# A change to a kernel

A Trainium2 kernel in raw Bass. Each change is traced through the code before it is run; then its result is given, and at the end why.

## The inputs

From the reference program:

~~~python
D_MODEL = 1024
BATCH = 1
SEQ = 256
DEPTH = 1
GDN_HEADS = 8
GDN_HEAD_DIM = 128
GDN_WIDTH = GDN_HEADS * GDN_HEAD_DIM
SSD_HEADS = 16
SSD_HEAD_DIM = 64
SSD_WIDTH = SSD_HEADS * SSD_HEAD_DIM
SSD_GROUPS = 2
SSD_STATE = 128
BC_WIDTH = SSD_GROUPS * SSD_STATE
MIX_WIDTH = GDN_WIDTH + SSD_WIDTH
CONV_K = 7
CHUNK = 64
N_EXPERTS = 16
EXPERT_FF = 512
EC_FACTOR = 2
EPS = 1e-6
DT_MIN = 1e-3
DT_MAX = 0.1
CONV_CH = 3 * GDN_WIDTH + SSD_WIDTH + 2 * BC_WIDTH
GATE_CH = GDN_WIDTH + SSD_WIDTH
SCALAR_CH = 4 * GDN_HEADS + 2 * SSD_HEADS
PROJ_OUT = CONV_CH + GATE_CH + SCALAR_CH
F32 = jnp.float32
DEPTH_2 = 2
BLOCK = 128
NEG = -1e30
MLA_HEADS = 8
MLA_Q_RANK = 256
MLA_KV_RANK = 128
MLA_NOPE = 64
MLA_ROPE = 32
MLA_V = 64
MLA_WIDTH = MLA_HEADS * MLA_V
ROPE_THETA = 10000.0
SWA_HEADS = 8
SWA_KV_HEADS = 2
SWA_GROUP = SWA_HEADS // SWA_KV_HEADS
SWA_HEAD_DIM = 64
SWA_WINDOW = 128
SWA_WIDTH = SWA_HEADS * SWA_HEAD_DIM
SWA_KV_WIDTH = SWA_KV_HEADS * SWA_HEAD_DIM
N_BRANCH = 3
def setup_inputs(seed=0):
    out = dict(first_inputs(seed))
    for name, value in second_inputs(seed + 1).items():
        if name != "x":
            out[name + "_2"] = value
    return out
def setup_inputs(seed=0):
    import zlib
    import numpy as np
    out = dict(_drawn_inputs(seed))
    spreads = {}
    factors = {'conv_b': 3.408,
     'gdn_norm_w': 4.728,
     'ssd_D': 5.606,
     'ssd_norm_w': 3.967,
     'norm2_w': 3.921,
     'b_ada_2': 2.773,
     'g_q_2': 8.0,
     'g_kv_2': 3.103,
     'sink_2': 28.578,
     'lam_k1_2': 8.0,
     'lam_k2_2': 19.842,
     'lam_q2_2': 2.817,
     'g_sub_2': 3.165}
    for name, (base, spread) in spreads.items():
        noise = np.random.default_rng([zlib.crc32(name.encode()), seed]).standard_normal(out[name].shape)
        drawn = base * np.exp(spread * noise) if base else spread * noise
        out[name] = __import__('jax').numpy.asarray(drawn.astype(out[name].dtype))
    for name, factor in factors.items():
        out[name] = (out[name] * factor).astype(out[name].dtype)
    return out
~~~

## The kernel

This version passes the check below. Parts that the changes do not touch are left out, as marked.

~~~python
import math
from contextlib import ExitStack
import concourse.bass as bass
from concourse import mybir
import numpy as np
P = 128
F32 = mybir.dt.float32
F32R = mybir.dt.float32r
ALU = mybir.AluOpType
ACT = mybir.ActivationFunctionType
AX_X = mybir.AxisListType.X
EPS = 1e-6
T = 256
TT = T // P
D = 1024
# ... lines 16 to 30 left out
NE, CAP, FF = 16, 32, 512
EG = P // CAP
L2 = 2
HM, NOPE, ROPE, VM = 8, 64, 32, 64
QK_M = NOPE + ROPE
HS, KVS, DS = 8, 2, 64
# ... lines 37 to 54 left out
V_GQ = V_GPRE + L2 * DK
V_GKV = V_GQ + L2 * 2
V_BADA = V_CB + CT
MODS = 3 * DK
V_GSUB = V_BADA + L2 * MODS
V_C = V_GSUB + L2
class Steps:
    def __init__(self, sem, names):
        self.sem, self.names, self.n = sem, names.split(), 0
    def at(self, name, r=0):
        return r * len(self.names) + self.names.index(name) + 1
    def one(self, name):
        due = self.names[self.n % len(self.names)]
        assert due == name, (due, name)
        self.n += 1
        return 1
# ... lines 71 to 93 left out
def constants_attention():
    pos = np.arange(T, dtype=np.float32)
    inv = np.float32(10000.0) ** (-np.arange(0, ROPE, 2, dtype=np.float32) / np.float32(ROPE))
    ang = (pos[:, None] * inv[None, :]).astype(np.float32)
    cs = np.concatenate([np.cos(ang), np.sin(ang)], 1).astype(np.float32)
    cs = cs.reshape(TT, P, ROPE).transpose(1, 0, 2).reshape(P, TT * ROPE)
# ... lines 100 to 104 left out
    far[:HS, :RELS] = np.where(np.abs(rel) <= WINDOW, 0, NEG)
    return np.concatenate([cs, ex, hot, far], 1).astype(np.float32)
LAM_INIT = [0.8 - 0.6 * math.exp(-0.3 * l) for l in range(L2)]
# ... lines 108 to 112 left out
def stream_plan():
    plan = [("w_in", 0, 0, DK, n * COLW, COLW) for n in range((CONV_CH + GATE_CH) // COLW)]
    for l in range(L2):
        plan += [("w_ada_2", l, 0, DK, n * COLW, COLW) for n in range(3 * D // COLW)]
    for k in range(0, MT, DK):
        plan += [("w_out", 0, k, DK, half * COLW, COLW) for half in range(2)]
    for g in range(NE // EG):
        for e in range(g * EG, (g + 1) * EG, 2):
            plan += [(w, (e, e + 1), k, DK // 2, 0, FF) for w, k in pair_order(e)]
        for e in range(g * EG, (g + 1) * EG, 2):
            plan += [("w_down", (e, e + 1), k, FF // P // 2, 0, D) for k in (0, FF // P // 2)]
    for l in range(L2):
        for b in range(3):
            section = [("w_in_2", l, 0, DK, c0, n) for c0, n in SECTIONS[b]]
            plan += section if b == 0 else section[1:]
            gate = [("w_in_2", l, 0, DK, GATES0 + b * D + c * COLW, COLW) for c in range(2)]
# ... lines 129 to 132 left out
            plan.append((("w_o_mla_2", "w_o_swa_2", "w_o_diff_2")[b], l, 0, BRANCH // P, 0, D))
# ... lines 134 to 136 left out
SECTIONS = [[(0, 512), (512, 416)], [(928, 512), (1440, 256), (1696, 512)],
            [(2208, 512), (2720, 512), (3232, 512), (3744, 512)]]
GATES0 = 4256
def hybrid_kernel(nc, A, out, scratch):
    plan = stream_plan()
    parts_of = [(n, i, -(-k * w // HI)) for n, (name, _, _, k, _, w) in enumerate(plan) if name in SPLIT
                for i in range(-(-k * w // HI))]
    n1, n2 = (next(n for n, block in enumerate(plan) if block[0] == name) for name in ("w_gate", "w_in_2"))
    slot = [n % 2 if n < n1 else RING if n == n1 + 5 else (n - n1 + (2 if n < n1 + 5 else 1)) % RING if n < n2 else (n - n2) % (RING - 1) for n in range(len(plan))]
    slot = [{4: 0, 0: 4}.get(s, s) if n1 <= n < n2 else s for n, s in enumerate(slot)]
    ctx = ExitStack()
    with ctx:
        def sem(name):
            return ctx.enter_context(nc.semaphore(name))
        def sb(name, *dims, where=None):
            return (where or ctx).enter_context(nc.sbuf_tensor(name, [P, *dims], F32))
        def twin(name, *dims, where=None):
            with ExitStack() as first:
                a = sb(name, *dims, where=first)
            return a, (where or ctx).enter_context(nc.sbuf_tensor(name + "_r", [P, *dims], F32R))
        bank = [ctx.enter_context(nc.psum_tensor(f"bank{i}", [P, 512], F32)) for i in range(8)]
# ... lines 158 to 165 left out
        xres = sb("xres", TT, D)
# ... lines 167 to 171 left out
        modc = sb("modc", L2 * MODS)
        g_sub = sb("g_sub", L2)
        one32 = sb("one32", 1)
        w_r = sb("w_r", DK, 2 * NE)
# ... lines 176 to 244 left out
        rot = sb("rot", TT, ROPE, where=post)
        g_post = sb("g_post", L2, D, where=post)
        bias = sb("bias", HS + HD, BIAS_W, where=post)
        ring += (bias[:].rearrange("p h n -> p (h n)"),)
        s_col = sb("s_col", L2, DK, where=post)
        sink = sb("sink", L2, HS, where=post)
        nlam = sb("nlam", L2, where=post)
        with ExitStack() as st:
# ... lines 253 to 259 left out
            affT = sb("affT", T, where=st)
# ... lines 261 to 331 left out
        def parts(block):
            name, i, k0, nk, c0, n = block
            if isinstance(i, tuple):
                return [A[name][0, e].rearrange("(p k) n -> p (k n)", p=P)[:, k0 * n:(k0 + nk) * n] for e in i]
            return [A[name][i].rearrange("(k p) n -> p k n", p=P)[:, k0:k0 + nk, c0:c0 + n]]
        def arrived(n):
            return 16 * sum(len(parts(plan[m])) for m in range(n + 1) if slot[m] == slot[n])
        def block_free(n):
            if plan[n][0] in SPLIT:
                return hi_read, max(h for h, part in enumerate(parts_of) if part[0] == n) + 1
# ... lines 342 to 345 left out
        for h, (n, i, m) in enumerate(parts_of):
# ... lines 347 to 353 left out
            hi_home.append((home, home_of.get(home)))
            home_of[home] = h
        homes = dict(w0=w_hi_r[0][:], w1=w_hi_r[1][:], q0=hq_r[:, 0, :], q1=hq_r[:, 1, :], g=hg_r[:], p=hp_r[:])
        def part_views(h):
            n, i, m = parts_of[h]
            nk, w = plan[n][3], plan[n][5]
            return [v[slot[n]][:, 0:nk * w].rearrange("p (k n) -> p k n", k=nk)[:, :, i * w // m:(i + 1) * w // m]
# ... lines 361 to 363 left out
        act_chain, dve_chain, pool_chain = sem("act_chain"), sem("dve_chain"), sem("pool_chain")
        front_pe = Steps(sem("front_pe"), "cols x0 x1 x2 x3 scal cs rows")
        front_act = Steps(sem("front_act"), "rms n0 n1 n2 n3 n4 n5 n6 n7 beta lnd eg ed")
# ... lines 367 to 396 left out
        ssd_arg_pe, ssd_exp = Steps(sem("ssd_arg_pe"), "unit"), Steps(sem("ssd_exp"), "unit")
# ... lines 398 to 409 left out
        ADA = [(0, None, 1), (2, 3, 4), (5, 6, 7), (8, 9, 10)]
# ... lines 411 to 421 left out
        n_out = next(n for n, block in enumerate(plan) if block[0] == "w_out")
        def wo_piece(q):
            n, at = n_out + q // 4, q % 4 * HI // 2
            return [v[slot[n]][:, at:at + HI // 2].rearrange("p (k n) -> p k n", k=2) for v in (ring, ring_r)] + [wo_home[q % 4]]
        out_pe = Steps(sem("out_pe"), "q")
        out_dve = Steps(sem("out_dve"), "q")
        load_moe, load_att, load_router, load_bias = sem("load_moe"), sem("load_att"), sem("load_router"), sem("load_bias")
        N_MOE, N_ATT, N_BIAS = 1, 1 + 2 + 4, 2
        pre_pe = Steps(sem("pre_pe"), "table b0 b1 b2 b3 b4 b5 b6 b7 b8 b9 b10 b11 g0 g1 g2 g3")
        pre_act = Steps(sem("pre_act"), "lam b0 b1 b2 b3 b4 b5 b6 b7 b8 b9 b10 b11")
        pre_dve = Steps(sem("pre_dve"), "table lam mod g0 g1 g2 g3")
        table_out, table_in, load_flip = sem("table_out"), sem("table_in"), sem("load_flip")
        rt_act = Steps(sem("rt_act"), "n0 n1 n2 rms exp hi0 hi1 affT")
        rt_dve = Steps(sem("rt_dve"), "same n3 sums max aff mask posn sel selw")
        rt_pe = Steps(sem("rt_pe"), "x0 x1 x2 x3 sums logits affT posn")
        rt_pool = Steps(sem("rt_pool"), "lo0 lo1")
        gat_pe = Steps(sem("gat_pe"), "k")
        gat_act = Steps(sem("gat_act"), "k")
        sw_pe = Steps(sem("sw_pe"), "bank")
        sw_dve = Steps(sem("sw_dve"), "bank")
        cmb_bank = [bank[i] for i in (6, 3, 7, 0)]
        ex_pe = Steps(sem("ex_pe"), "gate up hT y0 y1")
# ... lines 444 to 448 left out
        ln_act = Steps(sem("ln_act"), "n0 n1 n2 n3")
# ... lines 450 to 454 left out
        mp_act = Steps(sem("mp_act"), "rms c0 c1")
# ... lines 456 to 466 left out
        w2_pe = Steps(sem("w2_pe"), "q")
        w2_act = Steps(sem("w2_act"), "half0 rms0 half1 rms1")
        w2_dve = Steps(sem("w2_dve"), "x0 x1")
        w2_u = Steps(sem("w2_u"), "u00 u01 u10 u11")
        swapped, x_done = sem("swapped"), sem("x_done")
        def proj_jobs(b):
# ... lines 473 to 475 left out
            if b == 0:
                return [[("nat", 0, 512, t, [(cqkv[:, t, :], 0, 416, ACT.Copy, 1.0), (zb[:, t, 0:96], 416, 512, ACT.Silu, 1.0)]),
                         ("nat", 0, 416, t, [(zb[:, t, 96:512], 0, 416, ACT.Silu, 1.0)])] for t in range(TT)]
            if b == 1:
                return [[("T", i * 256, 256, None, [(flat(qbT[:, 2 * i:2 * i + 2, :]), 0, 512, ACT.Copy, DS ** -0.5)])
                         for i in range(2)],
                        [("T", 0, 128, None, [(kbT[:, 0, :], 0, 256, ACT.Copy, 1.0)]),
                         ("both", 0, 256, None, [(vb[:, t, :], 256 * t + 128, 256 * t + 256, ACT.Copy, 1.0) for t in range(TT)])],
                        [("nat", 0, 512, t, [(zb[:, t, :], 0, 512, ACT.Silu, 1.0)]) for t in range(TT)]]
            return [[("T", i * 256, 256, None, [(flat(dst[:, 2 * i:2 * i + 2, :]), 0, 512, ACT.Copy, s)]) for i in range(2)]
                    for dst, s in ((qcT, DD ** -0.5), (kcT, 1.0))] + \
                   [[("nat", 0, 512, t, [(vc[:, t, :], 0, 512, ACT.Copy, 1.0)]) for t in range(TT)]]
# ... lines 488 to 493 left out
        pj_before = [l * (4 + 8 + 6 + 6) for l in range(L2)]
# ... lines 495 to 510 left out
        def _(sp):
            sp.dma_start(xres[:], A["x"][0].rearrange("(t p) d -> p t d", p=P)).then_inc(load_x, 16)
            sp.dma_start(eye[:], A["tri"][:, 0, :]).then_inc(load_eye, 16)
            for i, (name, at, lo, n) in enumerate(ROW_LOADS):
                sp.dma_start(rows[at % P:at % P + n, at // P, :], A[name + "_rows"][lo:lo + n, :]).then_inc(load_rows, 16)
            sp.dma_start(wscal[:], A["w_in"][0].rearrange("(k p) n -> p k n", p=P)[:, :, PROJ - SCAL:PROJ]
                         ).then_inc(load_small, 16)
            for dst, name in ((brow, "dtb"), (arow, "alog"), (drow, "ssd_D")):
                lo = 0
                for part in (A[name] if isinstance(A[name], list) else [A[name]]):
                    n = part.shape[-1]
                    sp.dma_start(dst[:, lo:lo + n], part.to_broadcast([P, n])).then_inc(load_small, 16)
                    lo += n
            for n, (name, _, _, nk, _, w) in enumerate(plan):
                if slot[n] in slot[:n]:
                    sp.wait_ge(*block_free(max(m for m in range(n) if slot[m] == slot[n])))
                if n == n1:
                    sp.wait_ge(mix_ssd.sem, 1)
                if n >= n1 and slot[n] == RING - 1 and RING - 1 not in slot[n1:n]:
                    sp.wait_ge(out_pe.sem, 4)
                for i, src in enumerate(parts(plan[n])):
                    dst = ring[slot[n]][:, i * nk * w:(i + 1) * nk * w]
                    if not isinstance(plan[n][1], tuple):
                        dst = dst.rearrange("p (k n) -> p k n", k=nk)
                    sp.dma_start(dst, src).then_inc(landed[slot[n]], 16)
                if n == 0:
                    sp.dma_start(tri[:], A["tri"]).then_inc(load_tri, 16)
                if n == 1:
# ... lines 539 to 541 left out
                    sp.dma_start(slots[:], A["slots"]).then_inc(load_router, 16)
                    sp.dma_start(n2_rows[:], A["norm2_w"][0].rearrange("(p k) -> p k", p=P)).then_inc(load_router, 16)
# ... lines 544 to 551 left out
        def _(pe):
            taken = [0]
            def take(name):
# ... lines 555 to 559 left out
                pe.wait_ge(landed[slot[n]], arrived(n))
# ... lines 561 to 746 left out
            def ssd_args(u):
                if u >= 2:
                    pe.wait_ge(ssd_exp.sem, u - 1)
# ... lines 750 to 758 left out
            for r in range(GH // 2):
                n0, n1_, n2_ = ADA[r]
# ... lines 761 to 815 left out
                    last.then_inc(p_.sem, p_.one("S"))
# ... lines 817 to 819 left out
                    pe.wait_ge(a_.sem, a_.at("S", r))
# ... lines 821 to 852 left out
            def mix_transposes(i, b):
# ... lines 854 to 859 left out
                if i in (1, 2):
                    pe.wait_ge(ssd_exp.sem, 6 + i)
# ... lines 862 to 896 left out
            def token_transposes(half):
                for t in range(TT):
                    pe.wait_ge(out_dve.sem, 2 * half + t + 1)
                    for b in (2 * half, 2 * half + 1):
# ... lines 901 to 903 left out
                        if t:
                            last.then_inc(rt_pe.sem, rt_pe.one(f"x{b}"))
            def logit_sums(half):
                for j in range(4):
                    k = 4 * half + j
                    if half and j % 2 == 0:
                        pe.wait_ge(*((rt_act.sem, rt_act.at("n2")) if j == 0 else (rt_dve.sem, rt_dve.at("n3"))))
# ... lines 911 to 914 left out
            for k8 in range(2):
                for half in range(2):
                    take("w_out")
                    for j in range(4):
# ... lines 919 to 922 left out
                        if q == 12:
                            pe.wait_ge(load_bias, 16 * N_BIAS)
                            nc.tensor.matmul(bank[2][0:HS + HD, :], relb[0:BUCKETS, :], rel_c[0:BUCKETS, 0:2 * T], start=True, stop=True).then_inc(pre_pe.sem, pre_pe.one("table"))
# ... lines 926 to 943 left out
            pe.wait_ge(rt_act.sem, rt_act.at("n1"))
            logit_sums(0)
            token_transposes(1)
            logit_sums(1).then_inc(rt_pe.sem, rt_pe.one("sums"))
# ... lines 948 to 950 left out
            last.then_inc(rt_pe.sem, rt_pe.one("logits"))
# ... lines 952 to 954 left out
            last.then_inc(rt_pe.sem, rt_pe.one("affT"))
# ... lines 956 to 958 left out
            last.then_inc(rt_pe.sem, rt_pe.one("posn"))
# ... lines 960 to 971 left out
            pe.wait_ge(rt_act.sem, rt_act.at("hi1"))
# ... lines 973 to 1008 left out
            def combine_next():
# ... lines 1010 to 1012 left out
                if combined[0] == (0, NE // EG - 2):
                    pe.wait_ge(ex_dve.sem, ex_dve.at("y0", NE // EG - 2))
                    pe.wait_ge(ex_act.sem, ex_act.at("y1", NE // EG - 2))
# ... lines 1016 to 1071 left out
            for i in range(4):
                combine(i, NE // EG - 1).then_inc(cmb_pe.sem, 1)
            xs, os_ = [xT_hi[:], xT_r[:]], [oT_hi[:], oT_r[:]]
            def at(pair, *index):
                return [v[index] for v in pair]
# ... lines 1077 to 1134 left out
            for l in range(L2):
# ... lines 1136 to 1140 left out
                for b in range(3):
# ... lines 1142 to 1177 left out
                    if b == 0:
# ... lines 1179 to 1207 left out
                        for i in range(8):
                            src = qm if i < 4 else kf
# ... lines 1210 to 1214 left out
                            last.then_inc(tq_pe.sem, tq_pe.one("bank"))
# ... lines 1216 to 1288 left out
                        last.then_inc(ot_pe.sem, ot_pe.one("bank"))
# ... lines 1290 to 1306 left out
                        last.then_inc(ot_pe.sem, ot_pe.one("bank"))
# ... lines 1308 to 1333 left out
                        last.then_inc(yt_pe.sem, yt_pe.one("bank"))
                pe.wait_ge(gt_act.sem, groups_end(3 * l + 2))
                ws = []
                for t in range(TT):
                    pe.wait_ge(xs_dve.sem, xs_dve.at(f"y{2 * t + 1}", l))
                    for half in range(2):
# ... lines 1340 to 1351 left out
                        last.then_inc(w2_pe.sem, w2_pe.one("q"))
        @block.scalar
        def _(act):
            n_chain = [0]
            def link(ins):
                n_chain[0] += 1
                ins.then_inc(act_chain, 1)
                act.wait_ge(act_chain, n_chain[0])
            def f(o, i, fn, scale=1.0, bias=0.0, **kw):
                return nc.scalar.activation(o, i, fn, scale=scale, bias=bias, **kw)
            def warm(fn):
                f(small[:, 20:21], one32[:], fn)
            def rms(ssq, r, n):
# ... lines 1365 to 1368 left out
            rms(small[:, 0:2], small[:, 2:4], D).then_inc(front_act.sem, front_act.one("rms"))
# ... lines 1370 to 1439 left out
            def nat_copy(i):
# ... lines 1441 to 1446 left out
                f(o, v, ACT.Copy).then_inc(nat_out.sem, 1)
# ... lines 1448 to 1482 left out
            for r in range(GH // 2):
# ... lines 1484 to 1488 left out
                def rows_out(n):
                    act.wait_ge(ada_pe.sem, ada_pe.at("rows", n))
                    f(ntmp[:, n % 2, :], bank[6][:], ACT.Copy).then_inc(ada_act.sem, ada_act.one("rows"))
                n0, n1_, n2_ = ADA[r]
# ... lines 1493 to 1495 left out
                for s, h, p_, d_, a_, o_ in each():
                    act.wait_ge(p_.sem, p_.at("X5", r))
                    f(X[s], bank[1 + 3 * s][:].rearrange("p (i n) -> p i n", i=4), ACT.Copy).then_inc(a_.sem, a_.one("X5"))
                rows_out(n2_)
                for s, h, p_, d_, a_, o_ in each():
                    act.wait_ge(p_.sem, p_.at("Y6", r))
                    f(Y[s], bank[2 + 3 * s][:].rearrange("p (i n) -> p i n", i=4), ACT.Copy).then_inc(a_.sem, a_.one("Y6"))
# ... lines 1503 to 1506 left out
                for s, h, p_, d_, a_, o_ in each():
                    act.wait_ge(p_.sem, p_.at("S", r))
                    f(LT[:, h, 2:4, :], bank[3 * s][:, 0:2 * P].rearrange("p (i n) -> p i n", i=2), ACT.Copy
                      ).then_inc(a_.sem, a_.one("S"))
                for s, h, p_, d_, a_, o_ in each():
                    act.wait_ge(p_.sem, p_.at("Q2", r))
                    for i, (c, d) in enumerate(((1, 0), (0, 1))):
                        last = f(QS[s][:, c, :], bank[6 + s][:, i * P:(i + 1) * P], ACT.Copy,
                                 scale=eg[:, c, d * GH + h:d * GH + h + 1])
                    last.then_inc(a_.sem, a_.one("Q2"))
            def ssd_exps(u):
# ... lines 1518 to 1525 left out
                last.then_inc(ssd_exp.sem, ssd_exp.one("unit"))
            def state_copy(v):
                act.wait_ge(ssds_pe.sem, ssds_pe.at("h", v))
                f(hst[v % 2], bank[3][:], ACT.Copy).then_inc(ssds_act.sem, 1)
            ssd_exps(0)
            act.wait_ge(ssdh_pe.sem, 1)
            f(cbs.rearrange("p g n -> p (g n)"), bank[0][:], ACT.Copy).then_inc(ssdh_act.sem, ssdh_act.one("cb"))
# ... lines 1533 to 1536 left out
            def mix_copy(i):
# ... lines 1538 to 1541 left out
                if i < 4:
                    last = f(mixT_hi[0][:, 2 * i:2 * i + 2, :], b[:].rearrange("p (a n) -> p a n", a=2), ACT.Copy,
                             scale=cols[:, V_GDN:V_GDN + 1])
                else:
                    for j in range(2):
                        v = V_SSD + 2 * (i - 4) + j
                        last = f(mixT_hi[1][:, 2 * (i - 4) + j, :], b[:, j * T:(j + 1) * T], ACT.Copy, scale=cols[:, v:v + 1])
                last.then_inc(mixT_act.sem, 1)
            def out_high(q):
                act.wait_ge(landed[slot[n_out + q // 4]], arrived(n_out + q // 4))
                act.wait_ge(wo_read, q - 3)
                raw_, _, hi = wo_piece(q)
                f(hi, raw_, ACT.Copy).then_inc(wo_hi.sem, wo_hi.one("piece"))
# ... lines 1555 to 1579 left out
            def token_copies(b):
                act.wait_ge(rt_pe.sem, rt_pe.at(f"x{b}"))
                for j in range(2):
                    k = 2 * b + j
                    last = f(xT[:, k, :], bank[b][:, j * T:(j + 1) * T], ACT.Copy, scale=cols[:, V_N2 + k:V_N2 + k + 1])
                last.then_inc(rt_act.sem, rt_act.one(f"n{b}"))
            token_squares(0)
            link(token_squares(1))
            link(f(small[:, 4:6], small[:, 0:2], ACT.Identity, scale=1.0 / D, bias=EPS))
# ... lines 1589 to 1593 left out
            for t in range(TT):
                last = f(small[:, 6 + t:7 + t], small[:, 2 + t:3 + t], ACT.Ln, scale=1.0 / D, bias=small[:, 4 + t:5 + t])
            link(last)
            f(small[:, 6:8], small[:, 6:8], ACT.Exp, scale=-0.5).then_inc(rt_act.sem, rt_act.one("rms"))
            act.wait_ge(rt_act.sem, rt_act.at("rms"))
            def high_part(t):
                f(xn2[:, t, :], xres[:, t, :], ACT.Copy, scale=small[:, 6 + t:7 + t])
                f(xn2_hi[:, t, :], xres[:, t, :], ACT.Copy, scale=small[:, 6 + t:7 + t]).then_inc(rt_act.sem, rt_act.one(f"hi{t}"))
            act.wait_ge(rt_dve.sem, rt_dve.at("max"))
            for t in range(TT):
                last = f(aff[:, t, :], aff[:, t, :], ACT.Exp, scale=small[:, 6 + t:7 + t], accum_out=stat[:, 2 + t:3 + t])
            last.then_inc(rt_act.sem, rt_act.one("exp"))
            high_part(0)
            high_part(1)
            act.wait_ge(rt_pe.sem, rt_pe.at("affT"))
            f(affT[0:NE, :], bank[5][0:NE, 0:T], ACT.Copy).then_inc(rt_act.sem, rt_act.one("affT"))
            for k in range(DK):
                act.wait_ge(gat_pe.sem, k + 1)
                f(xsT[:, k, :], bank[4 + k % 4][:], ACT.Copy, scale=n2_rows[:, k:k + 1]).then_inc(gat_act.sem, 1)
            act.wait_ge(pre_dve.sem, pre_dve.at("lam"))
            f(lsum[:], lsum[:], ACT.Exp).then_inc(pre_act.sem, pre_act.one("lam"))
            def bias_out(h):
                act.wait_ge(pre_pe.sem, pre_pe.at(f"b{h}"))
                f(bias[:, h, :], bank[3 + 3 * (h % 2)][:, 0:BIAS_W], ACT.Copy).then_inc(pre_act.sem, pre_act.one(f"b{h}"))
            for gi in range(NE // EG):
# ... lines 1619 to 1629 left out
                f(hidT[:, gi % 2, :], bank[2][:], ACT.Copy).then_inc(ex_act.sem, ex_act.one("hT"))
                if gi == 1:
                    for h in range(8, HS + HD):
                        bias_out(h)
                act.wait_ge(ex_pe.sem, ex_pe.at("y1", gi))
                f(ysb[gi][:, 512:1024], bank[5][:], ACT.Copy).then_inc(ex_act.sem, ex_act.one("y1"))
            warm(ACT.Sqrt)
            def combine_squares(t):
                act.wait_ge(cmb_dve.sem, cmb_dve.at(f"h{t}"))
                link(f(hid[:].rearrange("p a n -> p (a n)"), xres[:, t, :], ACT.Square, accum_out=small[:, 8 + t:9 + t]))
                rms(small[:, 8 + t:9 + t], small[:, 10 + t:11 + t], D).then_inc(cmb_act.sem, cmb_act.one(f"t{t}"))
# ... lines 1641 to 1646 left out
            def ln_squares(l, t):
# ... lines 1648 to 1653 left out
                rms(small[:, t:t + 1], small[:, 2 + t:3 + t], D).then_inc(ln_rms.sem, ln_rms.one(f"t{t}"))
# ... lines 1655 to 1662 left out
            def latent_squares(t):
                act.wait_ge(pj_act.sem, pj_act.n)
                for i, (lo, n) in enumerate(((0, RQ), (RQ, RKV))):
# ... lines 1666 to 1674 left out
            for l in range(L2):
                for b in range(3):
# ... lines 1677 to 1679 left out
                    if b == 0:
# ... lines 1681 to 1686 left out
                        rms(stat3[:, 0:2], stat3[:, 4:6], RQ)
                        rms(stat3[:, 2:4], stat3[:, 6:8], RKV).then_inc(mp_act.sem, mp_act.one("rms"))
# ... lines 1689 to 1697 left out
                    if b == 0:
                        act.wait_ge(mp_pe.sem, mp_pe.at("c0", l))
                        for i in range(2):
                            v = V_GQ + 2 * l + i
                            last = f(cqT[:, i, :], bank[0][:, i * T:(i + 1) * T], ACT.Copy, scale=cols[:, v:v + 1])
                        last.then_inc(mp_act.sem, mp_act.one("c0"))
                        act.wait_ge(mp_pe.sem, mp_pe.at("c1", l))
                        f(cqT[:, 2, :], bank[1][:, 0:T], ACT.Copy, scale=cols[:, V_GKV + l:V_GKV + l + 1]
                          ).then_inc(mp_act.sem, mp_act.one("c1"))
                        for dst, widths in ((qm, ((0, 512), (512, 256))), (kvm, ((0, 512), (512, 512)))):
                            for t in range(TT):
                                for lo, n in widths:
                                    do_job((0, 0, 0, 0, [(dst[:, t, lo:lo + n], 0, n, ACT.Copy, 1.0)]))
                        warm(ACT.Exp)
                        for i in range(8):
                            act.wait_ge(tq_pe.sem, 8 * l + i + 1)
                            dst = qmT if i < 4 else kmT
                            f(dst[0:QK_M, 2 * (i % 4):2 * (i % 4) + 2, :], bank[i % 2][0:QK_M, :].rearrange("p (a n) -> p a n", a=2),
                              ACT.Copy).then_inc(tq_act.sem, tq_act.one("bank"))
# ... lines 1717 to 1721 left out
                    def token_extras(t):
# ... lines 1723 to 1726 left out
                        elif b == 2:
# ... lines 1728 to 1732 left out
                            rms(rr[:, t, 0:HD], rr[:, t, 0:HD], 2 * DD).then_inc(to_act.sem, to_act.one("t"))
# ... lines 1734 to 1740 left out
                          scale=g_sub[:, l:l + 1] if b == 2 else 1.0).then_inc(ot_act.sem, ot_act.one("bank"))
# ... lines 1742 to 1752 left out
                    for it in range(UNITS + 1):
                        if it < UNITS:
# ... lines 1755 to 1760 left out
                            for m in range(2):
                                src = bank[u % 2][:, m * T:(m + 1) * T] if b == 0 else prob[:, u % 2, m, :]
# ... lines 1763 to 1767 left out
                        if it >= 1:
# ... lines 1769 to 1773 left out
                            f(probT[:, u % 2, 0:w_], bank[2 + u % 2][:, 0:w_], ACT.Copy).then_inc(un_pT.sem, un_pT.one("unit"))
# ... lines 1775 to 1794 left out
                      ).then_inc(yt_act.sem, yt_act.one("bank"))
                warm(ACT.Sqrt)
                for t in range(TT):
                    for half in range(2):
                        act.wait_ge(w2_pe.sem, 4 * l + 2 * t + half + 1)
                        c = 8 + 2 * t
                        link(f(oa[:, half, :], bank[4 + 2 * half + t][:], ACT.Square, accum_out=stat3[:, c + half:c + half + 1]))
                        if half == 0:
                            f(stat3[:, c:c + 1], stat3[:, c:c + 1], ACT.Identity, scale=1.0 / D, bias=EPS
                              ).then_inc(w2_act.sem, w2_act.one(f"half{t}"))
                            act.wait_ge(w2_act.sem, w2_act.n)
                    f(stat3[:, 12 + t:13 + t], stat3[:, c + 1:c + 2], ACT.Sqrt, scale=1.0 / D, bias=stat3[:, c:c + 1]
                      ).then_inc(w2_act.sem, w2_act.one(f"rms{t}"))
# ... lines 1808 to 1811 left out
        def _(dve):
            n_chain = [0]
            def link(ins):
                n_chain[0] += 1
                ins.then_inc(dve_chain, 1)
                dve.wait_ge(dve_chain, n_chain[0])
# ... lines 1818 to 1830 left out
            dve.wait_ge(front_act.sem, front_act.at("rms"))
# ... lines 1832 to 1844 left out
            tt(sz[:, :, 0:NSC], scal[:, :, 2 * GH:SCAL], brow[:].unsqueeze(1).to_broadcast(both), ALU.add).then_inc(front_sz, 1)
# ... lines 1846 to 1954 left out
            for r in range(GH // 2):
# ... lines 1956 to 1967 left out
                n0, n1_, n2_ = ADA[r]
# ... lines 1969 to 2007 left out
            def ssd_sum(u):
                dve.wait_ge(ssd_exp.sem, u + 1)
# ... lines 2010 to 2030 left out
                last.then_inc(mixT_dve.sem, mixT_dve.one("bank"))
# ... lines 2032 to 2037 left out
            for u in range(8):
# ... lines 2039 to 2041 left out
                tt(W[u % 2].rearrange("p j c n -> p j (c n)"), EE[u % 2][:, 0].rearrange("p (j n) -> p j n", j=2),
                   cbs[:, u // 4].unsqueeze(1).to_broadcast([P, 2, TT * P]), ALU.mult).then_inc(ssd_w_dve.sem, ssd_w_dve.one("unit"))
                if u % 2:
# ... lines 2045 to 2048 left out
                    tt(yint[v][:].rearrange("p (h n) -> p h n", h=8), bank[3][:].rearrange("p (h n) -> p h n", h=8),
                       eg[:, c2, col:col + 8].unsqueeze(2).to_broadcast([P, 8, SP_]), ALU.mult
# ... lines 2051 to 2079 left out
            for c in range(TT):
                last = tt(gv[:, c].rearrange("p (h n) -> p h n", h=SG), ynat[:, c].rearrange("p (h n) -> p h n", h=SG),
                          r_[:, c * SG:(c + 1) * SG].unsqueeze(2).to_broadcast([P, SG, w]), ALU.mult)
# ... lines 2083 to 2091 left out
            n = HS + HD
            tt(table[0:n, :], bank[2][0:n, :], rel_c[0:n, 2 * T:4 * T], ALU.add
               ).then_inc(pre_dve.sem, pre_dve.one("table"))
            nc.vector.tensor_reduce(same, eye[:].rearrange("p (j e) -> p e j", j=4)[:, 0:NE, :], AX_X, ALU.add
# ... lines 2096 to 2101 left out
            dve.wait_ge(rt_pe.sem, rt_pe.at("x3"))
# ... lines 2103 to 2107 left out
            dve.wait_ge(rt_pe.sem, rt_pe.at("sums"))
            nc.vector.tensor_copy(work[:], bank[5][:, 0:T]).then_inc(rt_dve.sem, rt_dve.one("sums"))
            dve.wait_ge(rt_pe.sem, rt_pe.at("logits"))
            lg = bank[4][:, 0:TT * NE].rearrange("p (t e) -> p t e", t=TT)
            te = [P, TT, NE]
            link(nc.vector.tensor_reduce(stat[:, 0:2], lg, AX_X, ALU.max))
            tt(aff[:], lg, stat[:, 0:2].unsqueeze(2).to_broadcast(te), ALU.subtract).then_inc(rt_dve.sem, rt_dve.one("max"))
            dve.wait_ge(rt_act.sem, rt_act.at("exp"))
            link(nc.vector.reciprocal(stat[:, 4:6], stat[:, 2:4]))
            tt(aff[:], aff[:], stat[:, 4:6].unsqueeze(2).to_broadcast(te), ALU.mult).then_inc(rt_dve.sem, rt_dve.one("aff"))
            dve.wait_ge(rt_act.sem, rt_act.at("affT"))
            src = affT
            for i in range(CAP // 8):
                dst = work if i % 2 == 0 else affT
                link(nc.vector.max(best[0:NE, :], src[0:NE, :]))
                link(nc.vector.match_replace(dst[0:NE, :], best[0:NE, :], src[0:NE, :], -1.0))
                src = dst
            link(ts(work[0:NE, :], src[0:NE, :], 0.0, None, ALU.is_lt))
            link(nc.vector.tensor_tensor_scan(seqs[0:NE, :], ones_t[0:NE, :], work[0:NE, :], 0.0, ALU.mult, ALU.add))
            tt(seqs[0:NE, :], seqs[0:NE, :], work[0:NE, :], ALU.mult).then_inc(rt_dve.sem, rt_dve.one("mask"))
            dve.wait_ge(rt_pe.sem, rt_pe.at("posn"))
# ... lines 2129 to 2132 left out
            tec = [P, NE, CAP]
            sv = [sel[:, t, :].rearrange("p (e c) -> p e c", e=NE) for t in range(TT)]
            for t in range(TT):
                last = tt(sv[t], posn[:, t, :].unsqueeze(2).to_broadcast(tec), slots[:].unsqueeze(1).to_broadcast(tec), ALU.is_equal)
            last.then_inc(rt_dve.sem, rt_dve.one("sel"))
            dve.wait_ge(rt_dve.sem, rt_dve.at("sel"))
            for t in range(TT):
                last = tt(selw[:, t, :].rearrange("p (e c) -> p e c", e=NE), sv[t].bitcast(F32),
                          aff[:, t, :].unsqueeze(2).to_broadcast(tec), ALU.mult)
            last.then_inc(rt_dve.sem, rt_dve.one("selw"))
            dve.wait_ge(load_att, 16 * N_ATT)
# ... lines 2144 to 2146 left out
            link(tt(modc[:], modc[:], cols[:, V_BADA:V_BADA + L2 * MODS], ALU.add))
            dve.wait_ge(pre_act.sem, pre_act.at("lam"))
            link(tt(nlam[:], lsum[:, 1], lsum[:, 0], ALU.subtract))
            for l in range(L2):
# ... lines 2151 to 2159 left out
            for gi in range(NE // EG):
# ... lines 2161 to 2164 left out
                if gi == 2:
                    for i in range(4):
                        l, half = i // 2, i % 2
                        dve.wait_ge(pre_pe.sem, pre_pe.at(f"g{i}"))
                        v = g_post[:, l, half * 512:(half + 1) * 512]
# ... lines 2170 to 2189 left out
            def rotate(x1, x2, shape, o1, o2):
                c = [rot[:, :, i * 16:(i + 1) * 16] for i in range(2)]
                if len(shape) == 4:
                    c = [v.unsqueeze(2).to_broadcast(shape) for v in c]
# ... lines 2194 to 2222 left out
            for l in range(L2):
                for b in range(3):
                    n_b = 3 * l + b
                    if b == 0:
                        split_lo(read + 4)
                        dve.wait_ge(mp_act.sem, mp_act.at("rms", l))
# ... lines 2229 to 2251 left out
                    def maxima(u):
# ... lines 2253 to 2272 left out
                        if b == 1:
                            link(ins)
                            ins = tt(smx[:, t, 2 * i:2 * i + 2], nmx[:, u % 2, :], sink[:, l, 2 * i:2 * i + 2], ALU.add)
# ... lines 2276 to 2286 left out
                    def token_out(t):
# ... lines 2288 to 2292 left out
                        if b == 2:
# ... lines 2294 to 2296 left out
                            tt(o.rearrange("p (h n) -> p h n", h=HD), bank[4 + t][:].rearrange("p (h n) -> p h n", h=HD),
                               rr[:, t, 0:HD].unsqueeze(2).to_broadcast([P, HD, P]), ALU.mult).then_inc(to_dve.sem, to_dve.one("ss"))
                            dve.wait_ge(to_dve.sem, to_dve.at("ss", 2 * n_b + t))
                        else:
# ... lines 2301 to 2305 left out
                            link(tt(o.rearrange("p (h n) -> p h n", h=HM), bank[4 + t][:].rearrange("p (h n) -> p h n", h=HM),
                                    rr[:, t, :].unsqueeze(2).to_broadcast([P, HM, 64]), ALU.mult))
# ... lines 2308 to 2333 left out
                        ins.then_inc(os_dve.sem, os_dve.one("bank"))
# ... lines 2335 to 2367 left out
                    k, n = slice(4 * half, 4 * half + 4), slice(t * P, (t + 1) * P)
                    stt(out=xT_r[:, k, n], in0=bank[i][:].rearrange("p (a n) -> p a n", a=4), scalar=0.5,
                        in1=xT_hi[:, k, n].bitcast(F32), op0=ALU.mult, op1=ALU.subtract).then_inc(xs_dve.sem, xs_dve.one(f"y{i}"))
                    if i == 1:
                        split_lo(read + 1)
                split_lo(read + 3)
                read += 4
                for t in range(TT):
                    for half in range(2):
                        dve.wait_ge(w2_act.sem, w2_act.at(("half", "rms")[half] + str(t), l))
                        tt((tmp, z[1])[t][:, half, :], bank[4 + 2 * half + t][:], g_post[:, l, half * 512:(half + 1) * 512], ALU.mult
                           ).then_inc(w2_u.sem, w2_u.one(f"u{t}{half}"))
                    inverse(stat3[:, 12 + t:13 + t])
                    dve.wait_ge(w2_u.sem, w2_u.at(f"u{t}1", l))
                    for half in range(2):
                        cols_ = slice(half * 512, (half + 1) * 512)
                        last = stt(out=xres[:, t, cols_], in0=(tmp, z[1])[t][:, half, :], scalar=stat3[:, 12 + t:13 + t], in1=xres[:, t, cols_],
                                   op0=ALU.mult, op1=ALU.add)
                        if l == L2 - 1:
                            last.then_inc(x_done, 1)
                        elif half:
                            last.then_inc(w2_dve.sem, w2_dve.one(f"x{t}"))
                    if l < L2 - 1:
# ... lines 2391 to 2399 left out
        def _(pool):
            n_chain = [0]
            def link(ins):
                n_chain[0] += 1
                ins.then_inc(pool_chain, 1)
                pool.wait_ge(pool_chain, n_chain[0])
            for i, n in enumerate(conv_mine(True)):
# ... lines 2407 to 2435 left out
            for r in range(GH // 2):
                for s in range(2):
                    h, p_, o_ = 2 * r + s, gdn_pe[s], gdn_pool[s]
                    for src, dst, step, read in ((Xc, Xf, "X", "P5"), (Yc, Yf, "Y", "Y5")):
                        if r:
                            pool.wait_ge(p_.sem, p_.at(read, r - 1))
                        nc.gpsimd.tensor_tensor(dst[s].rearrange("p i (q n) -> p i q n", q=QN),
                                                src[:, h].rearrange("p c d n -> p (c d) n").unsqueeze(2).to_broadcast([P, 4, QN, SQ]),
                                                own.rearrange("p (q n) -> p q n", q=QN).unsqueeze(1).to_broadcast([P, 4, QN, SQ]),
                                                ALU.mult).then_inc(o_.sem, o_.one(step))
            for v in range(4):
# ... lines 2447 to 2450 left out
                nc.gpsimd.tensor_tensor(xw[v].rearrange("p (h n) -> p h n", h=8),
                                        xnat[:, c, gi * 512:(gi + 1) * 512].rearrange("p (h n) -> p h n", h=8),
                                        dted[:, c, col:col + 8].unsqueeze(2).to_broadcast([P, 8, SP_]), ALU.mult
                                        ).then_inc(ssds_pool.sem, ssds_pool.one("xw"))
            def skip_term(c):
# ... lines 2456 to 2458 left out
                nc.gpsimd.tensor_tensor(ynat[:, c].rearrange("p (h n) -> p h n", h=SH), xnat[:, c].rearrange("p (h n) -> p h n", h=SH),
                                        drow[:].unsqueeze(2).to_broadcast([P, SH, SP_]), ALU.mult
# ... lines 2461 to 2465 left out
            pool.wait_ge(mix_act.sem, mix_act.at("gdn"))
            r_ = small[:, 8:8 + TT * GH]
            link(nc.gpsimd.tensor_scalar(r_, r_, 1.0 / GD, EPS, ALU.mult, ALU.add))
            nc.gpsimd.tensor_tensor(r_, r_, small[:, 62:63].to_broadcast([P, TT * GH]), ALU.pow).then_inc(delta_norm, 1)
            pool.wait_ge(landed[slot[n_out]], arrived(n_out))
            for q in range(4):
                pool.wait_ge(mix_gdn.sem, q + 1)
                raw_, _, hi = wo_piece(q)
                nc.gpsimd.tensor_copy(hi, raw_).then_inc(wo_first.sem, wo_first.one("piece"))
            pool.wait_ge(wo_read, 8)
            pool.dma_start(rel_c, A["att"][:, TT * ROPE + P:]).then_inc(load_bias, 16)
            pool.dma_start(relb[0:BUCKETS, :], A["rel_bias_2"]).then_inc(load_bias, 16)
            pool.wait_ge(mixT_pe.sem, 8)
            pool.wait_ge(pre_dve.sem, pre_dve.at("table"))
            pool.dma_start(scratch[0:HS + HD, :], table[0:HS + HD, :]).then_inc(table_out, 16)
            pool.wait_ge(table_out, 16)
            pool.dma_start(strips[:], bass.AP(tensor=scratch.tensor, offset=0, ap=[[1, P], [2 * T, HS + HD], [1, BIAS_W]])
                           ).then_inc(table_in, 16)
            pool.wait_ge(out_dve.sem, 4)
            pool.dma_start(flip, A["att"][:, TT * ROPE:TT * ROPE + P]).then_inc(load_flip, 16)
            for i, n in enumerate(("q1", "q2", "k1", "k2")):
                pool.dma_start(lam[:, i], A[f"lam_{n}_2"].unsqueeze(0).to_broadcast([P, L2, DD])).then_inc(load_att, 16)
            for t in range(TT):
                pool.wait_ge(rt_act.sem, rt_act.at(f"hi{t}"))
                nc.gpsimd.tensor_tensor(xn2_r[:, t, :], xn2[:, t, :], xn2_hi[:, t, :].bitcast(F32), ALU.subtract
                                        ).then_inc(rt_pool.sem, rt_pool.one(f"lo{t}"))
            for o, src in ((rot[:], A["att"][:, 0:TT * ROPE].rearrange("p (t n) -> p t n", t=TT)),
                           (g_post[:], A["g_post_2"].unsqueeze(0).to_broadcast([P, L2, D])),
                           (sink[:], A["sink_2"].unsqueeze(0).to_broadcast([P, L2, HS]))):
                pool.dma_start(o, src).then_inc(load_att, 16)
            pool.dma_start(f_norm[:], A["final_norm_w"].rearrange("(l d) -> l d", l=1).to_broadcast([P, D])
                           ).then_inc(load_moe, 16)
            pool.wait_ge(pre_pe.sem, pre_pe.at("b11"))
            pool.wait_ge(sw_pe.sem, 2)
            for q in range(2 * len(parts_of)):
                n = parts_of[q // 2][0]
                raw_, _, hi = piece(q)
                if q % 2 == 0:
                    pool.wait_ge(landed[slot[n]], arrived(n))
# ... lines 2505 to 2507 left out
                    elif home == "q0":
                        pool.wait_ge(*block_free(max(m for m in range(n2) if slot[m] == RING - 1)))
# ... lines 2510 to 2514 left out
_INS = ["x", "norm1_w", "w_in", "conv_w", "conv_b", "gdn_A_log", "gdn_dt_bias", "gdn_norm_w", "ssd_A_log",
        "ssd_dt_bias", "ssd_D", "ssd_norm_w", "w_out", "norm2_w", "w_router", "w_gate", "w_up", "w_down",
        "final_norm_w", "c_2", "w_ada_2", "b_ada_2", "g_pre_2", "g_post_2", "w_in_2", "g_q_2", "w_uq_2", "g_kv_2",
        "w_ukv_2", "sink_2", "lam_q1_2", "lam_k1_2", "lam_q2_2", "lam_k2_2", "g_sub_2", "w_o_mla_2", "w_o_swa_2",
        "w_o_diff_2", "w_out_2", "rel_bias_2"]
def program(nc, arrays):
    A = {}
    consts = {"tri": constants_mixer(), "slots": constants_experts(), "att": constants_attention()}
    for name, a in list(arrays.items()) + list(consts.items()):
        A[name] = nc.dram_tensor(f"in_{name}_dram", a.shape, F32, kind="ExternalInput").ap()
        arrays[name] = a
    for name in ("norm1_w", "norm2_w", "ssd_norm_w", "gdn_norm_w", "conv_b", "g_pre_2", "g_q_2", "g_kv_2",
                 "b_ada_2", "g_sub_2", "c_2"):
        A[name + "_rows"] = A[name].rearrange("l (k p) -> (l k) p", p=P)
    A["conv_w_rows"] = A["conv_w"].rearrange("l j (k p) -> (l j k) p", p=P)
    A["dtb"] = [A[n].rearrange("l a h -> l (a h)") for n in ("gdn_dt_bias", "ssd_dt_bias")]
    A["alog"] = [A[n].rearrange("l a h -> l (a h)") for n in ("gdn_A_log", "ssd_A_log")]
    out = nc.dram_tensor("out_0_dram", (1, T, D), F32, kind="ExternalOutput").ap()
    scratch = nc.dram_tensor("scratch", (16, 2 * T), F32, kind="Internal").ap()
    hybrid_kernel(nc, A, out, scratch)
# ... lines 2535 to 2542 left out
~~~

## The check

Each version is built for the chip and then run in the instruction-level simulator with its race detector on. The run must end, and the outputs must be finite and agree with the reference within bounds. A version can fail by a data race, a semaphore race, a deadlock, NaN or inf, wrong values, a read of memory that it has not written, or a refusal by the build. The simulator fills memory that was never written with NaN and refuses most reads of bytes that still belong to an earlier tile.

## Change 1, to the kernel above

~~~diff
--- before.py
+++ after.py
@@ -2374,9 +2374,10 @@
                 read += 4
                 for t in range(TT):
                     for half in range(2):
-                        dve.wait_ge(w2_act.sem, w2_act.at(("half", "rms")[half] + str(t), l))
+                        dve.wait_ge(w2_pe.sem, 4 * l + 2 * t + half + 1)
                         tt((tmp, z[1])[t][:, half, :], bank[4 + 2 * half + t][:], g_post[:, l, half * 512:(half + 1) * 512], ALU.mult
                            ).then_inc(w2_u.sem, w2_u.one(f"u{t}{half}"))
+                    dve.wait_ge(w2_act.sem, w2_act.at(f"rms{t}", l))
                     inverse(stat3[:, 12 + t:13 + t])
                     dve.wait_ge(w2_u.sem, w2_u.at(f"u{t}1", l))
                     for half in range(2):
~~~

### Trace

1. The diff has one hunk, in the vector engine's block, in the tail of each `for l in range(L2)` pass.
 - First edit: the wait before the `tt` that multiplies a bank by `g_post` goes from `w2_act` (`half{t}` or `rms{t}`) to `w2_pe.sem, 4 * l + 2 * t + half + 1`. It touches banks 4 to 7, `tmp`, `z[1]` and `w2_u`.
 - Second edit: a wait for `w2_act` at `rms{t}` is added before `inverse(stat3[:, 12 + t:13 + t])`.

2. Are the new wait values right? `w2_pe` is `Steps(sem("w2_pe"), "q")`, with one increment per (t, half) by `last.then_inc(w2_pe.sem, w2_pe.one("q"))`, inside `for t` and then `for half`. For l=0 the four completions are 1, 2, 3, 4; for l=1 they are 5 to 8. The vector waits are 1 (t=0, half=0), 2, 3, 4, and for l=1 they are 5, 6, 7, 8. The scalar engine uses the same formula in `act.wait_ge(w2_pe.sem, 4 * l + 2 * t + half + 1)`. Only matmuls increment the semaphore, so no count is met early by a different engine. This closes.

3. Can the added wait hang? `w2_act` has the names `half0 rms0 half1 rms1`, so `rms0` at l=0 is 2 and `rms1` is 4; at l=1 they are 6 and 8. The scalar chain to `rms{t}` waits for `w2_pe`, for its own `act_chain` links and for `w2_act.n`. No printed line in it waits for a `w2_u` or `w2_dve` step of the same token. The matmuls wait for `xs_dve` at `y1` or `y3`, which the vector engine issues before this loop. No cycle appears.

4. Is `stat3[:, 12 + t]` written before `inverse` reads it? The scalar `ACT.Sqrt` writes it and carries the `rms{t}` increment. The vector wait for `rms{t}` now stands directly before `inverse`. The old code got the same order from the wait at half=1. This closes.

5. Are the `w2_u` products complete before the residual update? `dve.wait_ge(w2_u.sem, w2_u.at(f"u{t}1", l))` is kept. For l=0, t=0 it is 2, and both products are counted, since the increments are 1 for each `tt`. The `stt` reads `tmp` or `z[1]` after that. This closes.

6. May the products now overwrite `tmp` or `z[1]` while something else reads them? The earlier users of these buffers are partly in omitted lines. The matmul that gives `w2_pe` waits for `gt_act` at `groups_end(3 * l + 2)` and for `xs_dve`, so late gate work is ordered before it. The scalar lines printed here write `oa` and `stat3`, not `tmp` or `z[1]`. No fault follows from the printed lines.

7. What else reads the bank that the product reads? The scalar side has `link(f(oa[:, half, :], bank[4 + 2 * half + t][:], ACT.Square, ...))`, and the vector side has `tt(..., bank[4 + 2 * half + t][:], g_post...)`. Both read all 128 partitions of the same 512-column bank.
 - First trip, l=0, t=0, half=0: both wait for `w2_pe` at 1 and both read bank 4. The old vector wait was for `half0`, issued after the linked Square had completed. That wait is gone.
 - Second trip, half=1: both wait for 2 and read bank 6. The old wait for `rms0` came after that Square.
 - Middle trip, l=0, t=1, half=0: both wait for 3 and read bank 5.
 - Last trip, l=1, t=1, half=1: both wait for 8 and read bank 7.

8. Does any other line order the two reads? The new `rms{t}` wait comes after both products of token t. It orders the next token's products after this token's squares, but those use other banks. On the scalar side, the printed waits between the squares are for `w2_pe`, `act_chain` and `w2_act`, none of which the vector product increments. So in each of the eight trips the pair is released by one matmul completion and stays unordered.

9. Are two reads harmless? The Trainium skill's page "PSUM — Partial Sum Buffer" says that no: ScalarE and VectorE accesses to one bank and quadrant at the same time raise `PSUM_COLLISION`, reads against reads included, and the readers mostly get wrong data. Here all four quadrants are shared. The two instructions are each 512 columns long, so an overlap is likely, not a narrow window.

10. Is the later reuse of the banks safe? `w2_dve` `x{t}` follows both products through `w2_u` and both squares through `rms{t}`. What the next layer's matmuls wait for is left out, so nothing is decided on it.

11. The counts, the statistics and the products' own order hold. The fault met first is the unordered scalar and vector read of bank 4 at l=0, t=0, half=0, repeated on every trip. The forecast is a data race in the form of a PSUM bank conflict; the remaining doubt is whether the detector flags two reads.

Verdict before the run: it fails with a data race (chance of passing: 17 in 100).

### Result

The version failed with a data race.

~~~text
PsumBankConflict: PSUM bank conflict (core 0): Activation READ(bank4) and the earlier DVE READ(bank4) both use PSUM bank 4, partitions 0-31, and nothing orders them: the earlier instruction is DVE instruction #775 and engine Activation is only synchronized with DVE instructions through #768.
Prior Instruction I-10173 : DVE TensorTensor wait:S[w2_pe]>=1 out=[dt.float32@tmp_set:[[1024, 128], [1, 512]]] in=[dt.float32@bank4_set:[[512, 128], [1, 512]], dt.float32@g_post_set:[[2048, 128], [1, 512]]] op=AluOpType.mult  update:S[w2_u]++1
Current Instruction I-8250 : ACT Activation wait:S[w2_pe]>=1 out=[dt.float32@oa_set:[[1024, 128], [1, 512]], dt.float32@stat3_set+8:[[16, 128], [1, 1]]] in=[dt.float32@bank4_set:[[512, 128], [1, 512]], 0, 1, 0] func=ActivationFunctionType.Square  update:S[act_chain]++1
~~~

## Trying a fix

Steps 7 and 8 found this: DVE #775 (I-10173) is the product and I-8250 the Square, both released by `w2_pe` at 1 on bank 4. The replaced vector wait exposed it. Making the Square wait for the product orders all eight pairs without returning the product's wait for the Square.

~~~diff
--- before.py
+++ after.py
@@ -1798,4 +1798,5 @@
                     for half in range(2):
                         act.wait_ge(w2_pe.sem, 4 * l + 2 * t + half + 1)
+                        act.wait_ge(w2_u.sem, w2_u.at(f"u{t}{half}", l))
                         c = 8 + 2 * t
                         link(f(oa[:, half, :], bank[4 + 2 * half + t][:], ACT.Square, accum_out=stat3[:, c + half:c + half + 1]))
~~~

Each Square now follows the completed product on its bank, with `w2_u` counts 1 to 4 for l=0 and 5 to 8 for l=1. No cycle appears: both products of a token precede its `rms{t}` wait, and token 1 needs only token 0's finished squares. The remaining risk is an earlier reader of `tmp` or `z[1]` in an omitted line that the old wait also covered; the matmul's waits make that unlikely. Chance of passing: 88 in 100.

The patched version passed the check.

The pass confirms that the new `w2_u` wait removes the reported conflict without a deadlock, in the simulator, with no run on a chip. The patch cures the fault and keeps the change; a square can no longer start before its product has completed. "token 1 needs only token 0's finished squares" is false: token 1's products also wait for `w2_pe`, the vector engine also waits for `u01` before them, and token 1's squares wait for `u10` and `u11`. In the printed lines the vector engine's products of token 1 wait for no square of token 1, so these waits close no cycle.

## Why change 1 failed

The deciding rule comes from the Trainium skill's page "PSUM — Partial Sum Buffer": two engines may not use one bank and quadrant at once, two reads included. Before the change, `half{t}` and `rms{t}` were raised after the linked squares had completed, so each product followed its square. By that page a chip is harmed too whenever the reads overlap; the overlap on a chip was not run.

The trace in hindsight. The forecast was right, and by the real cause. Step 7 decided it by setting the scalar square beside the vector product, and steps 8 and 9 closed it. The failing run settles the open doubt of step 11: the checker does flag two reads. Steps 6 and 10 rested on left-out lines, for `tmp`, `z[1]` and the next layer's bank reuse; the failing run stopped before it could settle them, and the patched version ran to the end with no fault reported there.

To carry over. When a wait on another engine's step is removed, moved or replaced, check whether the old wait also kept the two engines' accesses to a PSUM bank apart. Two different engines among TensorE, ScalarE and VectorE must not access one bank and quadrant at the same time, and two reads count too.
